# A change to a kernel

A Trainium2 kernel in Tile for eight cores. Each change is traced through the code before it is run; then its result is given, and at the end why.

## The inputs

From the reference program:

~~~python
D_MODEL = 1024
BATCH = 1
SEQ = 256
DEPTH = 2
MIX_WIDTH = D_MODEL
POOL_WIDTH = MIX_WIDTH // 2
POOL_WINDOWS = (2, 4, 8, 16)
N_POOL_GROUPS = len(POOL_WINDOWS)
POOL_GROUP = POOL_WIDTH // N_POOL_GROUPS
ATTN_WIDTH = MIX_WIDTH - POOL_WIDTH
HEAD_DIM = 64
N_HEADS = ATTN_WIDTH // HEAD_DIM
N_KV_HEADS = 2
GQA_GROUP = N_HEADS // N_KV_HEADS
WINDOW = 128
BLOCK = 128
Q_OFF = POOL_WIDTH
K_OFF = Q_OFF + N_HEADS * HEAD_DIM
V_OFF = K_OFF + N_KV_HEADS * HEAD_DIM
IN_WIDTH = V_OFF + N_KV_HEADS * HEAD_DIM
N_KEYS = 128
N_EXPERTS = N_KEYS * N_KEYS
PEER_HEADS = 8
PEER_TOPK = 16
D_KEY = 256
D_HALF = D_KEY // 2
PEER_CHUNK = 128
RMS_EPS = 1e-6
N_MOD = 6
kernel_name = "hybrid_pool_swa_peer_adaln_trunk"
_drawn_inputs = setup_float32
def setup_float32(seed: int = 0) -> dict:
    key = jax.random.key(0)
    ks = jax.random.split(key, 20)
    f32 = jnp.float32
    nrm = lambda k, shape, s: jax.random.normal(k, shape, f32) * s
    return {
        "x": nrm(ks[0], (BATCH, SEQ, D_MODEL), 1.0),
        "c": nrm(ks[1], (BATCH, D_MODEL), 1.0),
        "w_ada": nrm(ks[2], (DEPTH, D_MODEL, N_MOD * D_MODEL), 0.5 * D_MODEL ** -0.5),
        "b_ada": nrm(ks[3], (DEPTH, N_MOD * D_MODEL), 0.02),
        "norm1_g": 1.0 + nrm(ks[4], (DEPTH, D_MODEL), 0.05),
        "norm2_g": 1.0 + nrm(ks[5], (DEPTH, D_MODEL), 0.05),
        "w_in": nrm(ks[6], (DEPTH, D_MODEL, IN_WIDTH), D_MODEL ** -0.5),
        "pool_w": nrm(ks[7], (DEPTH, N_POOL_GROUPS, POOL_GROUP, POOL_GROUP), POOL_GROUP ** -0.5),
        "pool_scale": 1.0 + nrm(ks[8], (DEPTH, POOL_WIDTH), 0.1),
        "q_norm_g": 1.0 + nrm(ks[9], (DEPTH, HEAD_DIM), 0.05),
        "k_norm_g": 1.0 + nrm(ks[10], (DEPTH, HEAD_DIM), 0.05),
        "attn_sinks": nrm(ks[11], (DEPTH, N_HEADS), 0.5),
        "mix_norm_g": 1.0 + nrm(ks[12], (DEPTH, MIX_WIDTH), 0.05),
        "w_out": nrm(ks[13], (DEPTH, MIX_WIDTH, D_MODEL), MIX_WIDTH ** -0.5),
        "peer_wq": nrm(ks[14], (DEPTH, D_MODEL, PEER_HEADS * D_KEY), D_MODEL ** -0.5),
        "peer_subkeys": nrm(ks[15], (DEPTH, 2, N_KEYS, D_HALF), D_HALF ** -0.5),
        "peer_u": nrm(ks[16], (DEPTH, N_EXPERTS, D_MODEL), D_MODEL ** -0.5),
        "peer_v": nrm(ks[17], (DEPTH, N_EXPERTS, D_MODEL), PEER_HEADS ** -0.5),
    }
def setup_float32(seed=0):
    import zlib
    import numpy as np
    out = dict(_drawn_inputs(seed))
    spreads = {}
    factors = {'norm2_g': 3.08, 'q_norm_g': 5.081, 'k_norm_g': 5.027, 'attn_sinks': 8.0}
    for name, (base, spread) in spreads.items():
        noise = np.random.default_rng([zlib.crc32(name.encode()), seed]).standard_normal(out[name].shape)
        drawn = base * np.exp(spread * noise) if base else spread * noise
        out[name] = __import__('jax').numpy.asarray(drawn.astype(out[name].dtype))
    for name, factor in factors.items():
        out[name] = (out[name] * factor).astype(out[name].dtype)
    return out
def setup_inputs():
    return {k: jnp.asarray(v).astype(jnp.bfloat16) for k, v in setup_float32(0).items()}
~~~

## The kernel

This version passes the check below.

~~~python
import numpy as np
from concourse import mybir
import concourse.bass as bass
AF = mybir.ActivationFunctionType
ALU = mybir.AluOpType
AX = mybir.AxisListType
BF = mybir.dt.bfloat16
F32 = mybir.dt.float32
F16 = mybir.dt.float16
U32 = mybir.dt.uint32
GROUP = [list(range(8))]
EPS = 1e-6
CORES = ("core_a", "core_b", "hbm")
WINDOWS = (2, 4, 8, 16)
NT = 16
def input_shard_spec():
    return {
        "w_ada": (None, None, CORES),
        "b_ada": (None, CORES),
        "peer_wq": (None, None, CORES),
        "peer_u": (None, CORES, None),
        "peer_v": (None, CORES, None),
    }
def bf16_np(a):
    import ml_dtypes
    return np.ascontiguousarray(a).astype(ml_dtypes.bfloat16)
PAIRS = ([(0, j) for j in range(16)] + [(1, j) for j in range(8)] + [(i, j) for i in (2, 3) for j in range(5)]
         + [(i, j) for i in range(4, 8) for j in range(3)] + [(i, 0) for i in range(8, 16)])
def tables():
    p = np.arange(128)
    a = np.zeros((128, 384), np.float32)
    a[:, 0:128] = np.eye(128)
    a[:, 128:256] = 1.0
    a[:, 256:384] = p[:, None] // 64 == p[None, :] // 64
    b = np.zeros((8, 128, 648), np.float32)
    b[:, :, 384:392] = p[:, None] // NT == np.arange(8)[None, :]
    inv = np.zeros((8, 4, 2, NT), np.float32)
    key = np.arange(256)
    for r in range(8):
        for hh in range(2):
            for q in range(128):
                h, t = q // NT, 128 * hh + NT * r + q % NT
                dist = t - key
                ok = (dist >= 0) & (dist < 128)
                row = np.where(ok, -(2.0 ** -(h + 1)) * dist, -1e30)
                if hh == 0:
                    b[r, q, 0:128] = row[0:128]
                else:
                    b[r, q, 128:384] = row
            for g, w in enumerate(WINDOWS):
                for t in range(NT):
                    inv[r, g, hh, t] = 1.0 / min(128 * hh + NT * r + t + 1, w)
    hi = bf16_np(inv).astype(np.float32)
    b[:, :, 392:520] = hi.reshape(8, 1, 128)
    b[:, :, 520:648] = (inv - hi).reshape(8, 1, 128)
    c = np.zeros((128, 1280 + 720), np.float32)
    c[:, 0:256] = 15 - np.repeat(np.arange(16), 16)
    c[:, 256:1280] = np.repeat(np.arange(128), 8)
    for v in range(3):
        for k in range(16):
            c[16 * v + k, 1280 + 240 * v + 112 + k] = 1.0
    d = np.zeros((128, 312), np.uint32)
    d[:, 0:256] = 127 - np.arange(256) % 128
    d[:, 256:310] = [255 - (16 * i + j) for i, j in PAIRS]
    return bf16_np(a), bf16_np(b.reshape(8 * 128, 648)), bf16_np(c), d
class Plan:
    def __init__(self):
        self.free, self.wrote, self.last = {}, {}, 0.0
    def op(self, eng, dur, dst, srcs):
        t = self.free.get(eng, 0.0)
        for x in srcs:
            w = self.wrote.get(x.name)
            if w:
                t = max(t, w[0] + (0.0 if eng == "PE" and w[1] == "PE" else 0.19 if w[1] == "PE" else 0.14))
        end = t + dur
        self.free[eng] = end
        if dst is not None:
            self.wrote[dst.name] = (end, eng)
        self.last = max(self.last, end)
    def when(self, *aps):
        return max(self.wrote.get(a.name, (0.0,))[0] for a in aps)
def free_size(ap):
    n = 1
    for k in ap.shape[1:]:
        n *= k
    return n
class Planned:
    def __init__(self, eng, key, plan):
        self.eng, self.key, self.plan = eng, key, plan
    def __getattr__(self, name):
        fn = getattr(self.eng, name)
        def call(*a, **k):
            r = fn(*a, **k)
            aps = [x for x in list(a) + list(k.values()) if hasattr(x, "shape") and hasattr(x, "dtype")]
            if not aps:
                self.plan.op(self.key, 1.28, None, [])
                return r
            n = max(free_size(x) for x in aps[:2]) if self.key != "PE" else free_size(aps[0])
            small = all(x.dtype in (BF, F16) for x in aps[:3])
            dur = {
                "PE": 0.027 if n <= 64 else n * 0.00055,
                "ACT": 0.08 + n * 0.00082,
                "DVE": 0.065 + n * (0.00052 if small else 0.00104),
                "POOL": 0.1 + n * 0.0022,
            }[self.key]
            self.plan.op(self.key, dur, aps[0], aps[1:])
            return r
        return call
def run(plan, have, *gens):
    live = [[0.0, g[1] * 0.2, n, g[0], None, g[2] if len(g) > 2 else None] for n, g in enumerate(gens)]
    while live:
        able = []
        for x in live:
            if x[4] is not None:
                if not all(k in have for k in x[4]):
                    continue
                x[0] = max([x[0]] + [have[k] for k in x[4]])
                x[4] = None
            able.append(x)
        assert able, "nothing can go on"
        x = min(able, key=lambda x: (max([x[0]] + [plan.free.get(e, 0.0) for e in (x[5] or ())]) + x[1], x[2]))
        plan.last = x[0]
        try:
            r = next(x[3])
        except StopIteration:
            live.remove(x)
            continue
        x[0] = plan.last
        if isinstance(r, list):
            x[4] = r
def kernel(tc, ins, outs):
    nc = tc.nc
    out = outs[0]
    a_np, b_np, c_np, d_np = tables()
    a_d = nc.inline_tensor(a_np, name="a_tab")
    b_d = nc.inline_tensor(b_np, name="b_tab")
    c_d = nc.inline_tensor(c_np, name="c_tab")
    d_d = nc.inline_tensor(d_np, name="d_tab")
    pid = nc.partition_id()
    with (
        tc.sbuf_pool(name="const", bufs=1) as cp,
        tc.sbuf_pool(name="wts", bufs=1) as wp,
        tc.sbuf_pool(name="work", bufs=1) as sp,
        tc.psum_pool(name="psT", bufs=2) as psT,
        tc.psum_pool(name="psA", bufs=2) as psA,
        tc.psum_pool(name="psG", bufs=2) as psG,
        tc.psum_pool(name="psO", bufs=2) as psO,
    ):
        plan = Plan()
        V_, S_, P_, T_ = (Planned(e, k, plan) for e, k in (
            (nc.vector, "DVE"), (nc.scalar, "ACT"), (nc.gpsimd, "POOL"), (nc.tensor, "PE")))
        rowsA = cp.tile([20, 128], BF, name="rowsA")
        rowsB = cp.tile([60, 128], BF, name="rowsB")
        ld = ld2 = nc.sync.dma_start
        epsc = cp.tile([128, 1], F32, name="epsc")
        V_.memset(epsc[:], EPS)
        S_.preload_act_table_set("natural_log_exp_and_others")
        ld(rowsA[0:8, :], ins["c"][0].rearrange("(r f) -> r f", f=128))
        ld2(rowsA[8:20, :], ins["b_ada"].rearrange("l (r f) -> (l r) f", f=128))
        cst = cp.tile([128, 384], BF, name="cst")
        ld(cst[:], a_d[:])
        def load_rows():
            ld2(rowsB[0:16, :], ins["norm1_g"].rearrange("l (r f) -> (l r) f", f=128))
            ld2(rowsB[16:32, :], ins["norm2_g"].rearrange("l (r f) -> (l r) f", f=128))
            for l in range(2):
                ld2(rowsB[32 + 8 * l:36 + 8 * l, :], ins["mix_norm_g"][l, 0:512].rearrange("(r f) -> r f", f=128))
                ld2(
                    rowsB[36 + 8 * l:40 + 8 * l, :].rearrange("h (g d) -> h g d", g=2),
                    ins["mix_norm_g"][l, 512:1024].rearrange("(g h d) -> h g d", g=2, h=4),
                )
            ld2(rowsB[48:56, :], ins["pool_scale"].rearrange("l (r f) -> (l r) f", f=128))
            for k, nm in enumerate(("q_norm_g", "k_norm_g")):
                ld2(rowsB[56 + 2 * k:58 + 2 * k, :].rearrange("l (g d) -> l g d", g=2),
                    ins[nm][:, :].unsqueeze(1).broadcast_to([2, 2, 64]))
        xall = sp.tile([128, 2, 1024], BF, name="xall", tag="Gr0")
        xown = sp.tile([32, 1024], BF, name="xown", tag="s20")
        tab = cp.tile([128, 648], BF, name="tab")
        tabc = cp.tile([128, 2000], BF, name="tabc")
        tabd = cp.tile([128, 312], U32, name="tabd")
        sinks = cp.tile([1, 16], BF, name="sinks")
        wada, w_in, w_out, wq, vw, subk, pw, uT = {}, {}, {}, {}, {}, {}, {}, {}
        recent = []
        def big(dst, src):
            d = ld(dst, src)
            recent.append(d.ins.name)
            if len(recent) > 3:
                tc.add_manual_dep(d.ins, recent[-4], mybir.DependencyInfo(
                    mybir.DependencyClass.Sync, mybir.DependencyReason.DATA), reason="few loads in flight")
        def load_ada(l):
            wada[l] = wp.tile([128, 8, 768], BF, name="ada", tag=("vw", "ada1")[l])
            for i in range(2):
                (ld if l == 0 else big)(wada[l][:, 4 * i:4 * i + 4, :],
                    ins["w_ada"][l, 512 * i:512 * i + 512].rearrange("(c p) n -> p c n", p=128))
        def load_win(l):
            w_in[l] = wp.tile([128, 8, 1280], BF, name="w_in")
            for i in range(8):
                big(w_in[l][:, i, :], ins["w_in"][l, 128 * i:128 * i + 128])
        def load_wout(l):
            pw[l] = wp.tile([128, 4, 128], BF, name="pw")
            big(pw[l][:], ins["pool_w"][l].rearrange("g c d -> c g d"))
            w_out[l] = wp.tile([128, 8, 1024], BF, name="w_out")
            for i in range(4):
                big(w_out[l][:, i, :], ins["w_out"][l, 128 * i:128 * i + 128])
            for g in range(2):
                for i in range(2):
                    big(w_out[l][g * 64:(g + 1) * 64, 4 + 2 * i:6 + 2 * i, :],
                        ins["w_out"][l, 512 + g * 256 + 128 * i:640 + g * 256 + 128 * i].rearrange("(h d) n -> d h n", d=64))
        def load_wq(l):
            subk[l] = wp.tile([128, 2, 128], BF, name="subk")
            big(subk[l][:], ins["peer_subkeys"][l].rearrange("p n d -> n p d"))
            wq[l] = wp.tile([128, 8, 256], BF, name="wq")
            big(wq[l][:], ins["peer_wq"][l].rearrange("(c p) n -> p c n", p=128))
        def load_v(l):
            vw[l] = wp.tile([128, 16, 1024], BF, name="vw", tag="vw")
            for i in range(16):
                big(vw[l][:, i, :], ins["peer_v"][l, 128 * i:128 * i + 128])
        def load_u(l):
            uT[l] = [wp.tile([128, 1024], BF, name=f"uT{j}") for j in range(16)]
            for j in range(16):
                big(uT[l][j][:], ins["peer_u"][l, 128 * j:128 * j + 128])
        ident = cst[:, 0:128]
        ones = cst[:, 128:256]
        blk = cst[:, 256:384]
        bias = tab[:, 0:384]
        hm = tab[:, 384:392]
        iotaI = tabc[:, 0:256].rearrange("p (i k) -> p i k", k=16)
        iotaB = tabc[:, 256:1280].rearrange("p (n t) -> p n t", t=8)
        load_ada(0)
        ld(xall[:], ins["x"][0].rearrange("(k p) d -> p k d", p=128))
        for k in range(2):
            ld(xown[NT * k:NT * k + NT, :], ins["x"][0, bass.ds(pid * NT + 128 * k, NT), :])
        load_rows()
        ld(tab[:], b_d[bass.ds(pid * 128, 128), :])
        ld(sinks[:], ins["attn_sinks"].rearrange("l h -> (l h)")[None, :])
        load_win(0)
        load_wout(0)
        load_wq(0)
        big(tabc[:], c_d[:])
        big(tabd[:], d_d[:])
        load_u(0)
        id16t = cp.tile([128, 128], F16, name="id16")
        V_.tensor_copy(id16t[:], ident)
        id16 = id16t[:]
        sm = cp.tile([128, 20], F32, name="sm")
        pt = psT.tile([128, 1024], BF, name="pt")
        T_.transpose(pt[:, 0:20], rowsA[:, :], ident[0:20, 0:20])
        V_.tensor_copy(sm[:], pt[:, 0:20])
        cond = cp.tile([128, 8], F16, name="cond")
        ce = cp.tile([128, 8], F32, name="ce")
        V_.tensor_scalar(ce[:], sm[:, 0:8], -1.0, 80.0, op0=ALU.mult, op1=ALU.min)
        S_.activation(ce[:], ce[:], AF.Exp)
        V_.tensor_scalar_add(ce[:], ce[:], 1.0)
        V_.reciprocal(ce[:], ce[:])
        V_.tensor_mul(cond[:], ce[:], sm[:, 0:8])
        smB = cp.tile([128, 60], F32, name="smB")
        qkg = cp.tile([128, 2], F32, name="qkg")
        def small_rows():
            pt = psT.tile([128, 1024], BF, name="pt")
            T_.transpose(pt[:, 0:60], rowsB[:, :], ident[0:60, 0:60])
            V_.tensor_copy(smB[:], pt[:, 0:60])
            V_.scalar_tensor_tensor(qkg[:], smB[:, 56:58], 0.125, smB[:, 58:60], op0=ALU.mult, op1=ALU.mult)
        n1g = lambda l: smB[:, 8 * l:8 + 8 * l]
        n2g = lambda l: smB[:, 16 + 8 * l:24 + 8 * l]
        mixg = lambda l: smB[:, 32 + 8 * l:40 + 8 * l]
        psc = lambda l: smB[:, 48 + 4 * l:52 + 4 * l]
        def either(dst, src, bias=0.0):
            n = free_size(dst)
            fast = 0.00052 if src.dtype in (BF, F16) else 0.00104
            (V_.tensor_copy if plan.free["DVE"] + n * fast + bias < plan.free["ACT"] + n * 0.00082 else S_.copy)(dst, src)
        def rsqrt(dst, src, scale):
            S_.activation(dst, src, AF.Ln, bias=epsc[:], scale=scale)
            S_.activation(dst, dst, AF.Exp, scale=-0.5)
        def exchange(dst, dst_ap, src_ap, stream, **kw):
            with tc.collective(replica_groups=GROUP, shared_outs=[dst], sems=1, stream=stream) as cc:
                (recv,) = cc.sems
                n = cc.remote_dma_broadcast_einops(dst_ap, src_ap, remote_sem=recv, **kw)
                cc.wait_inc(recv, n, acquire=[dst])
            n = free_size(src_ap)
            plan.wrote[dst.name] = (plan.when(src_ap) + (2.2 if n < 512 else 2.6 if n < 2048 else 4.0), "DMA")
        GATHER = dict(repeat="R p f -> S p R f")
        A2A = dict(rearrange="R p S f -> S p R f")
        mod = {}
        def do_mod(l, *keys):
            if keys:
                yield list(keys)
            pm = psG.tile([128, 512], F32, name="pg")
            for m in range(6):
                for k in range(8):
                    T_.matmul(pm[:, m:m + 1], wada[l][:, k, m * 128:(m + 1) * 128], cond[:, k:k + 1],
                              start=(k == 0), stop=(k == 7))
            if l == 0:
                small_rows()
            mown = cp.tile([128, 6], F32, name=f"mown{l}")
            V_.tensor_add(mown[:], pm[:, 0:6], sm[:, 8 + 6 * l:14 + 6 * l])
            md = cp.tile([128, 8, 6], F32, name=f"mod{l}")
            exchange(md[:], md[:], mown[:], "mod", **GATHER)
            have["md", l] = plan.when(md[:])
            yield [("md", l)]
            mf = md[:].rearrange("p r f -> p (r f)")
            A1 = cp.tile([128, 8], F32, name=f"A1_{l}")
            A2 = cp.tile([128, 8], F32, name=f"A2_{l}")
            V_.scalar_tensor_tensor(A1[:], mf[:, 8:16], 1.0, n1g(l), op0=ALU.add, op1=ALU.mult)
            V_.scalar_tensor_tensor(A2[:], mf[:, 32:40], 1.0, n2g(l), op0=ALU.add, op1=ALU.mult)
            mod[l] = dict(B1=mf[:, 0:8], A1=A1[:], g1=mf[:, 16:24], B2=mf[:, 24:32], A2=A2[:], g2=mf[:, 40:48])
            have["mod", l] = plan.when(A2[:])
            yield
        def bc(ap, n):
            return ap.unsqueeze(2).broadcast_to([128, ap.shape[1], n])
        H = [dict(), dict()]
        qz = cp.tile([128, 2, 2, 4, NT], F16, name="qz")
        P_.memset(qz[:], 0.0)
        have = {("hz", 0, 0): 0.0, ("hz", 0, 1): 0.0}
        def new_hz(hh):
            hz = sp.tile([128, 9, 8, NT], F16, name=f"hz{hh}", tag=f"hx{hh}")
            H[hh]["hz"] = hz
            return hz
        def tables_for(name):
            S_.preload_act_table_set(name)
        E = mybir.EngineType
        ssq = cp.tile([128, 2], F32, name="ssq")
        rx = cp.tile([128, 2], F32, name="rx")
        xn = sp.tile([128, 2, 1024], F16, name="xn", tag="ge0")
        S_.activation(xn[:, 0, :], xall[:, 0, :], AF.Square, accum_out=ssq[:, 0:1])
        V_.scalar_tensor_tensor(xn[:, 1, :], xall[:, 1, :], 1.0, xall[:, 1, :], op0=ALU.mult, op1=ALU.mult,
                                accum_out=ssq[:, 1:2])
        rsqrt(rx[:], ssq[:], 1.0 / 1024)
        for k in range(2):
            V_.tensor_scalar_mul(xn[:, k, :], xall[:, k, :], rx[:, k:k + 1])
        pt = psT.tile([128, 1024], BF, name="pt")
        for c in range(8):
            T_.transpose(pt[:, 32 * c:32 * c + 32], xown[:, 128 * c:128 * c + 128], ident[0:32, 0:32])
        x0 = sp.tile([128, 8, 2, NT], F32, name="x0")
        V_.tensor_copy(x0[:].rearrange("p c h t -> p (c h t)"), pt[:, 0:256])
        inv = cp.tile([128, 4, 2, NT], F32, name="inv")
        sinkr = cp.tile([128, 2], F32, name="sinkr")
        scs = {}
        for hh in range(2):
            scs[hh] = cp.tile([128, 257], F32, name=f"sc{hh}")
        def sinks_prep():
            P_.tensor_add(inv[:].rearrange("p g a t -> p (g a t)"), tab[:, 392:520], tab[:, 520:648])
            pg = psG.tile([128, 512], F32, name="pg")
            T_.matmul(pg[:, 0:16], ones[0:1, :], sinks[:], start=True, stop=True)
            sinkp = cp.tile([128, 2, 8], F32, name="sinkp")
            V_.tensor_mul(sinkp[:], pg[:, 0:16].rearrange("p (a h) -> p a h", h=8),
                          hm.unsqueeze(1).broadcast_to([128, 2, 8]))
            V_.reduce_sum(sinkr[:], sinkp[:], axis=AX.X)
            yield
        def h_first(hh):
            hz = new_hz(hh)
            pt = psT.tile([128, 1024], F16, name="pt")
            for c in range(8):
                T_.transpose(pt[:, 128 * c:128 * c + 128], xn[:, hh, c * 128:(c + 1) * 128], id16)
            for c in range(8):
                src = pt[:, 128 * c:128 * c + 128].rearrange("p (r t) -> p r t", t=NT)
                if hh == 0:
                    V_.tensor_scalar(hz[:, 1:9, c, :], src, mod[0]["A1"][:, c:c + 1], mod[0]["B1"][:, c:c + 1],
                                     op0=ALU.mult, op1=ALU.add)
                else:
                    S_.activation(hz[:, 1:9, c, :], src, AF.Identity, bias=mod[0]["B1"][:, c:c + 1],
                                  scale=mod[0]["A1"][:, c:c + 1])
            yield
        def norm_mod(xt, A, B, hs_out, key, bank):
            n = xt.shape[2]
            tk = 0 if key == "b" else key
            sq = sp.tile([128, 8, n], BF, name=f"sq{key}", tag=f"sq{tk}")
            S_.activation(sq[:], xt, AF.Square)
            xa = sp.tile([128, 8, n], F32, name=f"xa{key}", tag=f"xa{tk}")
            V_.tensor_mul(xa[:], xt, bc(A, n))
            yield
            p = bank()
            for c in range(8):
                T_.matmul(p[:, 0:n], ones, sq[:, c, :], start=(c == 0), stop=(c == 7))
            yield
            r = sp.tile([128, n], F32, name=f"rstd{key}", tag=f"rstd{tk}")
            rsqrt(r[:], p[:, 0:n], 1.0 / 1024)
            yield
            V_.tensor_mul(xa[:], xa[:], r[:].unsqueeze(1).broadcast_to([128, 8, n]))
            for i, h in enumerate(hs_out):
                V_.tensor_add(h, xa[:, :, NT * i:NT * i + NT], bc(B, NT))
            yield
        KT, VT = {}, {}
        def M(l, hs):
            nh, a = len(hs), hs[0]
            N = NT * nh
            key = "b" if nh == 2 else str(a)
            tk = a
            for hh in hs:
                yield [("hz", l, hh)]
            W = w_in[l]
            turn = [0]
            def bank():
                turn[0] += 1
                if nh == 2 and turn[0] % 2:
                    return psA.tile([128, 512], F32, name="pa")
                if l == 1 and a == 0:
                    return psO.tile([128, 512], F32, name="po")
                return psG.tile([128, 512], F32, name="pg")
            hw = sp.tile([128, 8, nh, 2, NT], F16, name=f"hw{key}", tag=f"hw{tk}")
            for i, hh in enumerate(hs):
                hz = H[hh]["hz"]
                if hh == 0:
                    P_.memset(hz[:, 0], 0.0)
                    edge = sp.tile([128, 8, NT], F16, name="edge")
                    V_.tensor_copy(edge[:], hz[:, 8])
                    H[0]["edge"] = edge
                else:
                    V_.tensor_copy(hz[:, 0], H[0]["edge"][:])
                V_.tensor_copy(hw[:, :, i], hz[:, bass.ds(pid, 2), :, :].rearrange("p s c t -> p c s t"))
            b1 = bank()
            for i, hh in enumerate(hs):
                for c in range(8):
                    T_.matmul(b1[:, 128 * i:128 * i + 128], W[:, c, 1024:1152], H[hh]["hz"][:, 1:9, c, :],
                              start=(c == 0), stop=(c == 7))
            sqk = sp.tile([128, 128 * nh], BF, name=f"sqk{key}", tag=f"sqk{tk}")
            S_.activation(sqk[:], b1[:, 0:128 * nh], AF.Square)
            plan.last = plan.free["PE"]
            yield
            b3, k0, p0 = (bank(), 0, 256) if nh == 2 else (b1, 320, 192)
            q0, s0 = 128 * nh, 128 * nh + 4 * N if nh == 2 else 448
            for hg in range(4):
                if hg == 2:
                    yield
                    T_.matmul(b3[:, k0:k0 + 128 * nh], blk, sqk[:], start=True, stop=True)
                for c in range(8):
                    for g in range(2):
                        o = 512 + 256 * g + 64 * hg
                        T_.matmul(b1[64 * g:64 * g + 64, q0 + N * hg:q0 + N * hg + N], W[:, c, o:o + 64], hw[:, c, :, 1, :],
                                  start=(c == 0), stop=(c == 7))
            rk = sp.tile([128, 128 * nh], F32, name=f"rk{key}", tag=f"rk{tk}")
            rsqrt(rk[:], b3[:, k0:k0 + 128 * nh], 1.0 / 64)
            yield
            for g in range(2):
                ss = slice(64 * g, 64 * g + 64)
                V_.tensor_copy(qz[ss, a:a + nh, g], b1[ss, q0:q0 + 4 * N].rearrange("p (h i t) -> p i h t", h=4, t=NT))
            kt_ = sp.tile([128, 128 * nh], F16, name=f"KT{key}", tag=f"KT{tk}")
            V_.scalar_tensor_tensor(kt_[:], b1[:, 0:128 * nh], qkg[:, l:l + 1], rk[:], op0=ALU.mult, op1=ALU.mult)
            for i, hh in enumerate(hs):
                KT[hh] = kt_[:, 128 * i:128 * i + 128]
            sqz = sp.tile([128, nh, 2, 4, NT], BF, name=f"sqz{key}", tag=f"sqz{tk}")
            S_.activation(sqz[:].rearrange("p i g h t -> p i (g h t)"), qz[:, a:a + nh].rearrange("p i g h t -> p i (g h t)"),
                          AF.Square)
            for g in range(4):
                for c in range(8):
                    T_.matmul(b3[:, p0 + 2 * N * g:p0 + 2 * N * g + 2 * N] if nh == 2 else b3[:, p0 + 32 * g:p0 + 32 * g + 32],
                              W[:, c, 128 * g:128 * g + 128],
                              hw[:, c].rearrange("p i s t -> p (i s t)"), start=(c == 0), stop=(c == 7))
            yield
            for i, hh in enumerate(hs):
                T_.matmul(b1[:, s0 + i:s0 + i + 1], sqz[:, i].rearrange("p g h t -> p (g h t)"), ones[:, 0:1],
                          start=True, stop=True)
            rr = sp.tile([128, nh], F32, name=f"rr{key}", tag=f"rr{tk}")
            rsqrt(rr[:], b1[:, s0:s0 + nh], 1.0 / 64)
            b4 = bank()
            off = {hs[0]: 0, hs[-1]: 128 * (nh - 1)}
            for hh in hs[::-1]:
                for kh in range(hh + 1):
                    T_.matmul(b4[:, off[hh] + 128 * kh:off[hh] + 128 * kh + 128], qz[:, hh].rearrange("p g h t -> p (g h t)"),
                              KT[kh], start=True, stop=True)
            pT = sp.tile([128, 4, nh, 32], F32, name=f"pT{key}", tag="pT")
            S_.copy(pT[:].rearrange("p g i t -> p (g i t)"), b3[:, p0:p0 + 8 * N])
            a2 = sp.tile([128, 4, nh, 32], F32, name=f"a2{key}", tag="a2")
            a4 = sp.tile([128, 4, nh, 32], F32, name=f"a4{key}", tag="a4")
            P_.tensor_add(a2[:, :, :, 1:32], pT[:, :, :, 1:32], pT[:, :, :, 0:31])
            P_.tensor_add(a4[:, 1:4, :, 3:32], a2[:, 1:4, :, 3:32], a2[:, 1:4, :, 1:30])
            P_.tensor_add(a2[:, 2:4, :, 7:32], a4[:, 2:4, :, 7:32], a4[:, 2:4, :, 3:28])
            P_.tensor_add(a4[:, 3, :, 16:32], a2[:, 3, :, 16:32], a2[:, 3, :, 8:24])
            P_.tensor_copy(a4[:, 0:3:2, :, 16:32], a2[:, 0:3:2, :, 16:32])
            P_.tensor_mul(a4[:, :, :, 16:32], a4[:, :, :, 16:32], inv[:, :, a:a + nh, :])
            pooled = sp.tile([128, 4, nh, NT], F16, name=f"pooled{key}", tag=f"pooled{tk}")
            P_.tensor_sub(pooled[:], a4[:, :, :, 16:32], pT[:, :, :, 16:32])
            yield
            bv, v0 = (b1, 0) if nh == 2 else (b4, 256)
            for i, hh in enumerate(hs):
                for c in range(8):
                    T_.matmul(bv[:, v0 + 128 * i:v0 + 128 * i + 128], W[:, c, 1152:1280], H[hh]["hz"][:, 1:9, c, :],
                              start=(c == 0), stop=(c == 7))
            vT = sp.tile([128, 128 * nh], F16, name=f"vT{key}", tag=f"vT{tk}")
            S_.copy(vT[:], bv[:, v0:v0 + 128 * nh])
            nmx, den, prs = {}, {}, {}
            for hh in hs[::-1]:
                nk, sc = 128 * (hh + 1), scs[hh]
                V_.tensor_copy(sc[:, nk:nk + 1], sinkr[:, l:l + 1])
                V_.scalar_tensor_tensor(sc[:, 0:nk], b4[:, off[hh]:off[hh] + nk], rr[:, hh - a:hh - a + 1],
                                        bias[:, 128 * hh:128 * hh + nk], op0=ALU.mult, op1=ALU.add)
                nmx[hh] = sp.tile([128, 1], F32, name=f"nmx{hh}")
                V_.tensor_reduce(nmx[hh][:], sc[:, 0:nk + 1], axis=AX.X, op=ALU.max, negate=True)
                yield
                prs[hh] = sp.tile([128, 257], F16, name=f"pr{hh}")
                den[hh] = sp.tile([128, 1], F32, name=f"den{hh}")
                S_.activation(prs[hh][:, 0:nk + 1], sc[:, 0:nk + 1], AF.Exp, bias=nmx[hh][:], accum_out=den[hh][:])
            vt_ = sp.tile([128, 128 * nh], F16, name=f"VT{key}", tag=f"VT{tk}")
            pt = psT.tile([128, 1024], F16, name="pt")
            for i in range(nh):
                T_.transpose(pt[:, 128 * i:128 * i + 128], vT[:, 128 * i:128 * i + 128], id16)
            S_.copy(vt_[:], pt[:, 0:128 * nh])
            for i, hh in enumerate(hs):
                VT[hh] = vt_[:, 128 * i:128 * i + 128]
            yield
            for hh in hs[::-1]:
                nk = 128 * (hh + 1)
                V_.reciprocal(den[hh][:], den[hh][:])
                V_.tensor_scalar_mul(prs[hh][:, 0:nk], prs[hh][:, 0:nk], den[hh][:])
            yield
            pt = psT.tile([128, 1024], F16, name="pt")
            prT = sp.tile([128, 128 * (2 * nh - 1 + (a if nh == 1 else 0))], F16, name=f"prT{key}", tag=f"prT{tk}")
            col, n = {}, 0
            for hh in hs[::-1]:
                for kh in range(hh + 1):
                    T_.transpose(pt[:, 128 * n:128 * n + 128], prs[hh][:, 128 * kh:128 * kh + 128], id16)
                    col[hh, kh] = 128 * n
                    n += 1
            V_.tensor_copy(prT[:, 0:128 * n], pt[:, 0:128 * n])
            yield
            y = sp.tile([128, 8, nh, NT], F32, name=f"y{key}", tag=f"y{tk}")
            yf = y[:].rearrange("p c i t -> p c (i t)")
            ysq = sp.tile([128, 8, N], BF, name=f"ysq{key}", tag=f"ysq{tk}")
            b5 = bank()
            def square_sum(hf):
                cs = slice(4 * hf, 4 * hf + 4)
                S_.activation(ysq[:, cs], yf[:, cs], AF.Square)
                V_.tensor_mul(yf[:, cs], yf[:, cs], bc(mixg(l)[:, cs], N))
            def sum_squares(hf):
                for c in range(4):
                    T_.matmul(b5[:, 384 + N * hf:384 + N * hf + N], ones, ysq[:, 4 * hf + c, :], start=(c == 0), stop=(c == 3))
            for g in range(4):
                T_.matmul(b5[:, 256 + N * g:256 + N * g + N], pw[l][:, g, :], pooled[:, g].rearrange("p i t -> p (i t)"),
                          start=True, stop=True)
            V_.tensor_mul(yf[:, 0:4], b5[:, 256:256 + 4 * N].rearrange("p (g t) -> p g t", g=4), bc(psc(l), N))
            for i, hh in enumerate(hs):
                for kh in range(hh + 1):
                    T_.matmul(b5[:, 128 * i:128 * i + 128], VT[kh], prT[:, col[hh, kh]:col[hh, kh] + 128],
                              start=(kh == 0), stop=(kh == hh))
            square_sum(0)
            for g in range(2):
                ss = slice(g * 64, g * 64 + 64)
                V_.tensor_copy(y[ss, 4:8], b5[ss, 0:128 * nh].rearrange("p (i g h t) -> p g h i t", g=2, h=4, t=NT)[:, g])
            yield
            square_sum(1)
            sum_squares(0)
            yield
            sum_squares(1)
            ry = sp.tile([128, 2 * N], F32, name=f"ry{key}", tag=f"ry{tk}")
            rsqrt(ry[:], b5[:, 384:384 + 2 * N], 1.0 / 512)
            yn = sp.tile([128, 8, N], F16, name=f"yn{key}", tag=f"yn{tk}")
            V_.tensor_mul(yn[:].rearrange("p (a c) t -> p a c t", a=2), yf.rearrange("p (a c) t -> p a c t", a=2),
                          ry[:].rearrange("p (a t) -> p a t", a=2).unsqueeze(2).broadcast_to([128, 2, 4, N]))
            yield
            b6 = bank()
            for c in range(8):
                for k in range(8):
                    T_.matmul(b6[:, N * c:N * c + N], w_out[l][:, k, c * 128:c * 128 + 128], yn[:, k, :],
                              start=(k == 0), stop=(k == 7))
            yield
            x1 = sp.tile([128, 8, nh, NT], F32, name=f"x1{key}")
            x1f = x1[:].rearrange("p c i t -> p c (i t)")
            xin = x0[:].rearrange("p c i t -> p c (i t)") if nh == 2 else H[a]["x"]
            V_.tensor_mul(x1f, b6[:, 0:8 * N].rearrange("p (c t) -> p c t", c=8), bc(mod[l]["g1"], N))
            V_.tensor_add(x1f, x1f, xin)
            for i, hh in enumerate(hs):
                H[hh]["x1"] = x1[:, :, i, :]
            yield
            h2 = {hh: sp.tile([128, 8, NT], F16, name=f"h2{hh}") for hh in hs}
            yield from norm_mod(x1f, mod[l]["A2"], mod[l]["B2"], [h2[hh][:] for hh in hs], key, bank)
            for hh in hs:
                h2a = sp.tile([128, 8, 8, NT], F16, name=f"h2a{hh}", tag=f"hx{hh}")
                exchange(h2a[:], h2a[:].rearrange("p r c t -> p r (c t)"), h2[hh][:].rearrange("p c t -> p (c t)"), f"q{hh}", **GATHER)
                H[hh]["h2a"] = h2a
                have["h2a", l, hh] = plan.when(h2a[:])
            yield
        def subkeys(l):
            pt = psT.tile([128, 1024], BF, name="pt")
            for p in range(2):
                T_.transpose(pt[:, 128 * p:128 * p + 128], subk[l][:, p, :], ident)
            subT = sp.tile([128, 256], BF, name="subT")
            S_.copy(subT[:], pt[:, 0:256])
            subk[l] = subT
            yield
        def Q(l, hh):
            yield [("h2a", l, hh)]
            s = H[hh]
            pq = psT.tile([128, 512], F32, name="pq", tag="pt")
            for p in range(2):
                for c in range(8):
                    T_.matmul(pq[:, 128 * p:128 * p + 128], wq[l][:, c, 128 * p:128 * p + 128], s["h2a"][:, :, c, :],
                              start=(c == 0), stop=(c == 7))
            qb = sp.tile([128, 2, 128], F16, name=f"qb{hh}")
            S_.copy(qb[:].rearrange("p q t -> p (q t)"), pq[:, 0:256])
            yield
            pS = psT.tile([128, 512], F32, name="pS", tag="pt")
            for p in range(2):
                T_.matmul(pS[:, 128 * p:128 * p + 128], qb[:, p], subk[l][:, 128 * p:128 * p + 128], start=True, stop=True)
            s["pS"] = pS
            yield from Ra(l, hh)
        def Ra(l, hh):
            s = H[hh]
            OP, STEP = ALU, 0.33
            sE = sp.tile([128, 2, 128], F32, name=f"sE{hh}")
            flat = lambda t: t.rearrange("p q n -> p (q n)").bitcast(U32)
            V_.scalar_tensor_tensor(flat(sE[:]), s["pS"][:, 0:256].bitcast(U32), 0xFFFFFF80, tabd[:, 0:256],
                                    op0=OP.bitwise_and, op1=OP.bitwise_or)
            yield
            tv = sp.tile([128, 2, 16], F32, name=f"tv{hh}")
            s2 = sp.tile([128, 2, 128], F32, name=f"s2{hh}", tag=f"s2{hh}")
            for p in range(2):
                V_.max(tv[:, p, 0:8], sE[:, p])
            yield
            for p in range(2):
                V_.match_replace(s2[:, p], tv[:, p, 0:8], sE[:, p], -1e30)
            yield
            for p in range(2):
                V_.max(tv[:, p, 8:16], s2[:, p])
            yield
            cand = sp.tile([128, 54], F32, name=f"cand{hh}")
            u, w = tv[:, 0], tv[:, 1]
            V_.tensor_scalar_add(cand[:, 0:16], w, u[:, 0:1])
            V_.tensor_scalar_add(cand[:, 16:24], w[:, 0:8], u[:, 1:2])
            V_.tensor_tensor(cand[:, 24:34].rearrange("p (i j) -> p i j", i=2), u[:, 2:4].unsqueeze(2).broadcast_to([128, 2, 5]),
                             w[:, 0:5].unsqueeze(1).broadcast_to([128, 2, 5]), op=OP.add)
            V_.tensor_tensor(cand[:, 34:46].rearrange("p (i j) -> p i j", i=4), u[:, 4:8].unsqueeze(2).broadcast_to([128, 4, 3]),
                             w[:, 0:3].unsqueeze(1).broadcast_to([128, 4, 3]), op=OP.add)
            V_.tensor_scalar_add(cand[:, 46:54], u[:, 8:16], w[:, 0:1])
            ti = sp.tile([128, 2, 16], U32, name=f"ti{hh}")
            V_.tensor_single_scalar(flat(ti[:]), flat(tv[:]), 127, op=OP.bitwise_and)
            yield
            cE = sp.tile([128, 54], F32, name=f"cE{hh}")
            V_.scalar_tensor_tensor(cE[:].bitcast(U32), cand[:].bitcast(U32), 0xFFFFFF00, tabd[:, 256:310],
                                    op0=OP.bitwise_and, op1=OP.bitwise_or)
            tif = sp.tile([128, 2, 16], F16, name=f"tif{hh}")
            S_.activation(tif[:], ti[:], AF.Copy, bias=127.0, scale=-1.0)
            yield
            bv = sp.tile([128, 16], F32, name=f"bv{hh}")
            c2 = sp.tile([128, 54], F32, name=f"c2{hh}")
            V_.max(bv[:, 0:8], cE[:])
            yield
            V_.match_replace(c2[:], bv[:, 0:8], cE[:], -1e30)
            yield
            V_.max(bv[:, 8:16], c2[:])
            yield
            ku = sp.tile([128, 2, 16], U32, name=f"ku{hh}")
            V_.tensor_scalar(ku[:, 0, :], bv[:].bitcast(U32), 255, 4, op0=OP.bitwise_and, op1=OP.logical_shift_right)
            V_.tensor_single_scalar(ku[:, 1, :], bv[:].bitcast(U32), 15, op=OP.bitwise_and)
            nb = sp.tile([128, 1], F32, name=f"nb{hh}")
            V_.tensor_scalar_mul(nb[:], bv[:, 0:1], -1.0 if (l, hh) == (1, 0) else -0.5)
            yield
            kf = sp.tile([128, 2, 16], F16, name=f"kf{hh}")
            V_.tensor_copy(kf[:], ku[:])
            th = sp.tile([128, 2, 16], F32, name=f"th{hh}")
            if (l, hh) == (1, 0):
                S_.activation(th[:, 0, :], bv[:], AF.Exp, bias=nb[:])
            else:
                S_.activation(th[:, 0, :], bv[:], AF.Tanh, bias=nb[:], scale=0.5)
            yield
            L = sp.tile([128, 2, 16, 16], F16, name=f"L{hh}")
            pk = sp.tile([128, 3, 16], F16, name=f"pk{hh}")
            gs = sp.tile([128, 1], F32, name=f"gs{hh}")
            for p in range(2):
                V_.tensor_tensor(L[:, p], kf[:, p, :].unsqueeze(1).broadcast_to([128, 16, 16]), iotaI, op=OP.is_equal)
            if (l, hh) != (1, 0):
                V_.tensor_scalar(th[:, 1, :], th[:, 0, :], -1.0, 1.0, op0=OP.mult, op1=OP.add)
            yield
            V_.tensor_mul(L[:, 0], L[:, 0], tif[:, 0, :].unsqueeze(2).broadcast_to([128, 16, 16]))
            if (l, hh) != (1, 0):
                V_.reciprocal(th[:, 1, :], th[:, 1, :])
            V_.tensor_mul(L[:, 1], L[:, 1], tif[:, 1, :].unsqueeze(2).broadcast_to([128, 16, 16]))
            if (l, hh) != (1, 0):
                V_.scalar_tensor_tensor(th[:, 0, :], th[:, 0, :], 1.0, th[:, 1, :], op0=OP.add, op1=OP.mult)
            yield
            with nc.allow_low_precision("indices below 128 are exact"):
                V_.reduce_sum(pk[:, 0, :], L[:, 0].rearrange("p i k -> p k i"), axis=AX.X)
                V_.reduce_sum(gs[:], th[:, 0, :], axis=AX.X)
                V_.reduce_sum(pk[:, 1, :], L[:, 1].rearrange("p i k -> p k i"), axis=AX.X)
            V_.reciprocal(gs[:], gs[:])
            yield
            V_.tensor_scalar_mul(pk[:, 2, :], th[:, 0, :], gs[:])
            yield
            pt = psT.tile([128, 1024], F16, name="pt")
            T_.transpose(pt[0:48, 0:128], pk[:].rearrange("p a k -> p (a k)"), id16)
            pkS = sp.tile([48, 128], F16, name=f"pkS{hh}")
            V_.tensor_copy(pkS[:], pt[0:48, 0:128])
            pkR = sp.tile([48, 8, NT], F16, name=f"pkR{hh}")
            exchange(pkR[:], pkR[:], pkS[:].rearrange("p (s t) -> p s t", t=NT), f"k{hh}", **A2A)
            s["pkR"] = pkR
            have["pkR", l, hh] = plan.when(pkR[:])
            yield
        def Rb(l, hh):
            yield [("pkR", l, hh)]
            s = H[hh]
            pkR = s["pkR"]
            pX = psT.tile([128, 512], F32, name="pX", tag="pt")
            for v in range(3):
                for h in range(8):
                    o = 1280 + 240 * v + 112 - 16 * h
                    T_.matmul(pX[:, NT * v:NT * v + NT], tabc[0:48, o:o + 128], pkR[:, h, :], start=(h == 0), stop=(h == 7))
            pkT = sp.tile([128, 3, NT], F16, name=f"pkT{hh}")
            V_.tensor_copy(pkT[:].rearrange("p a t -> p (a t)"), pX[:, 0:3 * NT])
            yield
            Gs = sp.tile([128, 128, NT], F16, name=f"Gs{hh}", tag=f"Gs{hh}")
            for b in range(2):
                oh1 = sp.tile([128, 128, 8], F16, name="oh1", bufs=2)
                oh2 = sp.tile([128, 128, 8], F16, name="oh2", bufs=2)
                tb = lambda a: pkT[:, a, 8 * b:8 * b + 8].unsqueeze(1).broadcast_to([128, 128, 8])
                V_.tensor_tensor(oh1[:], iotaB, tb(0), op=ALU.is_equal)
                yield
                V_.tensor_tensor(oh2[:], iotaB, tb(1), op=ALU.is_equal)
                yield
                V_.tensor_mul(oh1[:], oh1[:], tb(2))
                yield
                pool, name = ((psO, "po"), (psG, "pg"))[hh]
                pGs = []
                for bb in range(2):
                    pG = pool.tile([128, 512], F32, name=name)
                    for q in range(4):
                        t = 4 * bb + q
                        T_.matmul(pG[:, 128 * q:128 * q + 128], oh2[:, :, t], oh1[:, :, t], start=True, stop=True)
                    pGs.append(pG)
                yield
                for bb in range(2):
                    t0 = 8 * b + 4 * bb
                    either(Gs[:, :, t0:t0 + 4], pGs[bb][:].rearrange("p (q n) -> p n q", q=4))
                    yield
            Gr = sp.tile([128, 8, 16, NT], F16, name=f"Gr{hh}")
            exchange(Gr[:], Gr[:].rearrange("p r i t -> p r (i t)"), Gs[:].rearrange("p (s i) t -> p s (i t)", i=16),
                     f"g{hh}", **A2A)
            s["Gr"] = Gr
            have["Gr", l, hh] = plan.when(Gr[:])
            yield
        def U(l):
            for j in range(16):
                if l == 0:
                    pt = psG.tile([128, 1024], BF, name="pu", tag="pg")
                else:
                    pt = psT.tile([128, 1024], BF, name="pt")
                for c in range(8):
                    T_.transpose(pt[:, 128 * c:128 * c + 128], uT[l][j][:, 128 * c:128 * c + 128], ident)
                either(uT[l][j][:], pt[:], 1.5)
                have["u", l, j] = plan.when(uT[l][j][:])
                plan.last = max(plan.free["PE"], have["u", l, j] - 1.5)
                yield
        def A(l, hh, stop=None):
            yield [("h2a", l, hh)]
            s = H[hh]
            ge = sp.tile([128, 16, 128], F16, name=f"ge{hh}", tag=f"ge{hh}")
            pas = []
            def gelu():
                jj, pa = pas.pop(0)
                S_.activation(ge[:, 4 * jj:4 * jj + 4, :].rearrange("p j t -> p (j t)"), pa[:], AF.Gelu)
            for jj in range(4):
                pa = psA.tile([128, 512], F32, name="pa")
                for q in range(4):
                    j = 4 * jj + q
                    yield [("u", l, j)]
                    for c in range(8):
                        T_.matmul(pa[:, 128 * q:128 * q + 128], uT[l][j][:, 128 * c:128 * c + 128], s["h2a"][:, :, c, :],
                                  start=(c == 0), stop=(c == 7))
                    yield
                pas.append((jj, pa))
                if stop is not None and jj == 1:
                    yield [stop]
                while pas and (stop is None or jj > 0):
                    gelu()
            s["ge"] = ge
            have["ge", l, hh] = plan.last
            yield
        def gating(l, hh):
            yield [("Gr", l, hh), ("ge", l, hh)]
            s = H[hh]
            ge = s["ge"]
            for i in range(4):
                gv = ge[:, 4 * i:4 * i + 4, :].rearrange("p j (r t) -> p j r t", t=NT)
                V_.tensor_mul(gv, gv, s["Gr"][:, :, 4 * i:4 * i + 4, :].rearrange("p r j t -> p j r t"))
                yield
            have["gate", l, hh] = plan.last
        def O(l, hh):
            yield [("gate", l, hh), ("ge", l, 1)]
            s = H[hh]
            ge = s["ge"]
            oS = sp.tile([128, 8, 8, NT], F16, name=f"oS{hh}", tag=f"Gs{hh}")
            for c0, c1 in ((0, 4), (4, 6), (6, 8)):
                po = psO.tile([128, 512], F32, name="po")
                for c in range(c0, c1):
                    for j in range(16):
                        T_.matmul(po[:, 128 * (c - c0):128 * (c - c0) + 128], vw[l][:, j, 128 * c:128 * c + 128], ge[:, j, :],
                                  start=(j == 0), stop=(j == 15))
                    if c < c1 - 1:
                        yield
                either(oS[:, :, c0:c1, :].rearrange("p s c t -> p c s t"),
                     po[:, 0:128 * (c1 - c0)].rearrange("p (c s t) -> p c s t", c=c1 - c0, t=NT))
                yield
            oR = sp.tile([128, 8, 8, NT], F16, name=f"oR{hh}", tag=f"hx{hh}")
            exchange(oR[:], oR[:].rearrange("p r c t -> p r (c t)"), oS[:].rearrange("p s c t -> p s (c t)"), f"o{hh}", **A2A)
            s["oR"] = oR
            have["oR", l, hh] = plan.when(oR[:])
            yield
        def N(l, hh):
            yield [("oR", l, hh), ("mod", l)]
            s = H[hh]
            oR = s["oR"]
            pf = psG.tile([128, 512], F32, name="pg")
            for r in range(8):
                T_.matmul(pf[:, 0:128], id16, oR[:, r].rearrange("p c t -> p (c t)"), start=(r == 0), stop=(r == 7))
            x2 = sp.tile([128, 8, NT], F32, name=f"x2{hh}")
            V_.tensor_mul(x2[:], pf[:, 0:128].rearrange("p (c t) -> p c t", c=8), bc(mod[l]["g2"], NT))
            V_.tensor_add(x2[:], x2[:], s["x1"])
            s["x"] = x2[:]
            yield
            if l == 0:
                hn = sp.tile([128, 8, NT], F16, name=f"hn{hh}")
                yield from norm_mod(x2[:], mod[1]["A1"], mod[1]["B1"], [hn[:]], hh, lambda: psG.tile([128, 512], F32, name="pg"))
                hz = new_hz(hh)
                exchange(hz[:, 1:9], hz[:, 1:9].rearrange("p r c t -> p r (c t)"), hn[:].rearrange("p c t -> p (c t)"),
                         f"h{hh}", **GATHER)
                have["hz", 1, hh] = plan.when(hz[:])
            else:
                xb = sp.tile([128, 8, NT], BF, name=f"xb{hh}")
                V_.tensor_copy(xb[:], x2[:])
                yield
                pt = psT.tile([128, 1024], BF, name="pt")
                for c in range(8):
                    T_.transpose(pt[0:NT, 128 * c:128 * c + 128], xb[:, c, :], ident)
                xo = sp.tile([NT, 1024], BF, name="xo", tag=f"xo{hh}")
                V_.tensor_copy(xo[:], pt[0:NT, :])
                s["xo"] = xo
                fin = wp.tile([NT, 8, 1024], BF, name=f"fin{hh}", tag=("w_in", "w_out")[hh])
                exchange(fin[:], fin[:], xo[:], f"h{hh}", **GATHER)
                ld(out[0, 128 * hh:128 * hh + 128].rearrange("(r p) d -> p r d", p=NT), fin[:])
            yield
        LNEXP, GELU = "natural_log_exp_and_others", "gelu_and_others"
        with tc.manual_schedule(engines={E.PE, E.Activation, E.DVE}):
            def do(*steps):
                for f, *a in steps:
                    f(*a)
                yield
            def after(*keys):
                yield list(keys)
            def mark(key, delay):
                have[key] = max(plan.free.values()) + delay
                yield
            def at(t):
                have["at", t] = t
                yield [("at", t)]
            def clock0():
                plan.free = {k: 29.5 for k in ("PE", "ACT", "DVE", "POOL")}
                plan.wrote = {}
                plan.last = 29.5
                have["hz", 0, 0] = have["hz", 0, 1] = 29.5
            go = lambda *gens: run(plan, have, *gens)
            go((do_mod(0), 0))
            go((h_first(0), 0))
            go((h_first(1), 0))
            clock0()
            both = ("h2a", 0, 0), ("h2a", 0, 1)
            mixed = ("h2a", 1, 1)
            D, P, U_ = ("DVE",), ("PE",), ("PE", "ACT")
            go(
                (M(0, (0, 1)), 0), (chain(after(("h2a", 0, 0)), subkeys(0)), 0), (Q(0, 0), 1, D),
                (chain(after(("hz", 0, 0)), sinks_prep()), 1),
                (chain(after(*both), do((tables_for, GELU), (load_v, 0), (load_ada, 1), (load_win, 1), (load_wout, 1))), -9),
                (chain(after(("pkR", 0, 1)), do((load_wq, 1))), -9),
                (Q(0, 1), 2, D),
                (chain(at(43.0), U(0)), 3, ("PE",)),
                (chain(A(0, 0), A(0, 1), do((tables_for, LNEXP), (load_u, 1)), mark("u1", 5.0)), 4, P),
                (do_mod(1, ("ge", 0, 1)), 1, P),
                (Rb(0, 0), 0, D), (Rb(0, 1), 2, D), (gating(0, 0), -1, D), (gating(0, 1), 2, D),
                (chain(O(0, 0), O(0, 1), do((load_v, 1))), 3, P),
                (N(0, 0), -1), (N(0, 1), 0), (chain(after(("mod", 1), ("oR", 0, 0)), subkeys(1)), 1),
                (M(1, (0,)), 0), (M(1, (1,)), 1),
                (Q(1, 0), 1, D), (chain(after(("hz", 1, 0), "u1"), U(1)), 3, ("PE",)),
                (chain(A(1, 0, mixed), A(1, 1)), 4, P),
                (chain(after(mixed), do((tables_for, GELU))), -9),
                (Q(1, 1), 2, D),
                (Rb(1, 0), 0, D), (Rb(1, 1), 2, D), (gating(1, 0), -1, D), (gating(1, 1), 2, D),
                (chain(O(1, 0), O(1, 1)), 3, P),
                (N(1, 0), -1), (N(1, 1), -1),
            )
def first(gen, n):
    for _ in range(n):
        yield next(gen)
def chain(*gens):
    for g in gens:
        yield from g
~~~

## The check

Each version is built for the chip and then run in the instruction-level simulator with its race detector on. The run must end, and the outputs must be finite and agree with the reference within bounds. A version can fail by a data race, a semaphore race, a deadlock, NaN or inf, wrong values, a read of memory that it has not written, or a refusal by the build. The simulator fills memory that was never written with NaN and refuses most reads of bytes that still belong to an earlier tile. Tile gives a tile its slot at its first write; tiles of one tag take their slots in the order in which the code first writes them, while other ready work may be reordered; a deadlock over slots is found when the kernel is built. The race detector takes semaphore waits and drains, with what follows from them, as order. Queue order serves between TensorE's matmuls and transposes, except in the row-tile case below; on another engine it does not order a compute instruction's write after an earlier compute instruction's read, whatever the distance. It also counts as data races, when nothing orders them, two engines on one PSUM bank and 32-partition quadrant, reads included; two matmuls from different row tiles of one tiling mode into one bank and quadrant; and two Pool instructions in which different Q7 cores both read or both write the same 16 partitions, the cores being counted from each operand's start partition. A wait on an engine's compute instruction covers its earlier compute instructions. Most reads of SBUF or PSUM bytes last written under another tensor's name are refused, padding included.

## Change 1, to the kernel above

~~~diff
--- before.py
+++ after.py
@@ -469,7 +469,7 @@
             pooled = sp.tile([128, 4, nh, NT], F16, name=f"pooled{key}", tag=f"pooled{tk}")
             P_.tensor_sub(pooled[:], a4[:, :, :, 16:32], pT[:, :, :, 16:32])
             yield
-            bv, v0 = (b1, 0) if nh == 2 else (b4, 256)
+            bv, v0 = b1, 0
             for i, hh in enumerate(hs):
                 for c in range(8):
                     T_.matmul(bv[:, v0 + 128 * i:v0 + 128 * i + 128], W[:, c, 1152:1280], H[hh]["hz"][:, 1:9, c, :],
@@ -514,11 +514,12 @@
             y = sp.tile([128, 8, nh, NT], F32, name=f"y{key}", tag=f"y{tk}")
             yf = y[:].rearrange("p c i t -> p c (i t)")
             ysq = sp.tile([128, 8, N], BF, name=f"ysq{key}", tag=f"ysq{tk}")
+            ym = sp.tile([128, 8, N], F32, name=f"ym{key}", tag=f"xa{tk}")
             b5 = bank()
             def square_sum(hf):
                 cs = slice(4 * hf, 4 * hf + 4)
                 S_.activation(ysq[:, cs], yf[:, cs], AF.Square)
-                V_.tensor_mul(yf[:, cs], yf[:, cs], bc(mixg(l)[:, cs], N))
+                V_.tensor_mul(ym[:, cs], yf[:, cs], bc(mixg(l)[:, cs], N))
             def sum_squares(hf):
                 for c in range(4):
                     T_.matmul(b5[:, 384 + N * hf:384 + N * hf + N], ones, ysq[:, 4 * hf + c, :], start=(c == 0), stop=(c == 3))
@@ -542,7 +543,7 @@
             ry = sp.tile([128, 2 * N], F32, name=f"ry{key}", tag=f"ry{tk}")
             rsqrt(ry[:], b5[:, 384:384 + 2 * N], 1.0 / 512)
             yn = sp.tile([128, 8, N], F16, name=f"yn{key}", tag=f"yn{tk}")
-            V_.tensor_mul(yn[:].rearrange("p (a c) t -> p a c t", a=2), yf.rearrange("p (a c) t -> p a c t", a=2),
+            V_.tensor_mul(yn[:].rearrange("p (a c) t -> p a c t", a=2), ym[:].rearrange("p (a c) t -> p a c t", a=2),
                           ry[:].rearrange("p (a t) -> p a t", a=2).unsqueeze(2).broadcast_to([128, 2, 4, N]))
             yield
             b6 = bank()
@@ -864,7 +865,7 @@
                 (chain(O(0, 0), O(0, 1), do((load_v, 1))), 3, P),
                 (N(0, 0), -1), (N(0, 1), 0), (chain(after(("mod", 1), ("oR", 0, 0)), subkeys(1)), 1),
                 (M(1, (0,)), 0), (M(1, (1,)), 1),
-                (Q(1, 0), 1, D), (chain(after(("hz", 1, 0), "u1"), U(1)), 3, ("PE",)),
+                (Q(1, 0), 0, D), (chain(after(("hz", 1, 0), "u1"), U(1)), 3, ("PE",)),
                 (chain(A(1, 0, mixed), A(1, 1)), 4, P),
                 (chain(after(mixed), do((tables_for, GELU))), -9),
                 (Q(1, 1), 2, D),
~~~

### Trace

1. The hunks, in order.
 - V projection: for nh == 1 the target moves from b4 columns 256:384 to b1 columns 0:128. For nh == 2 it was already b1, 0.
 - New SBUF tile ym, [128, 8, N] F32, tag `xa{tk}`, one buffer.
 - `square_sum` writes its product to ym instead of in place on yf.
 - yn reads ym instead of yf.
 - `(Q(1, 0), 0, D)`: the priority goes from 1 to 0, which moves instruction order.

2. Which live values of b1 does V overwrite when nh = 1, N = 16? Columns are K 0:128, q 128:192, pool 192:320, k-sums 320:448, and s0 at 448. K is read by `S_.activation(sqk[:], b1[:, 0:128 * nh], AF.Square)` and by `kt_`, both traced before V. The pool columns are read by the pT copy and 448 by the rr rsqrt, also before. V's `start=(c == 0)` clears bits over the whole bank, as the Trainium skill's PSUM page states, but every other b1 group has stopped by then. No value is lost.

3. Is there a bank collision between PE writing b1 and ACT or DVE reading it? These are accesses to one tile, so Tile places the waits. V now lies in a different bank from the scores in b4, so the vT copy and the DVE score read no longer share one.

4. b1 now lives until the vT copy, past b4's first write. Two buffers serve each tag and PE is under `manual_schedule`. Could a foreign tile of that tag land between b1 and the V matmuls? If that tile's slot cannot come free either, a later tile would wait for b1's release, while that release sits behind it on PE: a deadlock.
 - M(1,(1,)) uses "pg". N(0,1) also uses pg, but its exchange gives `("hz", 1, 1)`, so its tiles come before. Rb(1,1) waits for pkR, which follows M's h2a. N(1,·) is later, and U(1) takes psT. Its tiles are b1, b4, b5, b6 and `norm_mod`'s p: b5 waits for vT, which needs nothing of b5. Closed.
 - M(1,(0,)) uses "po". Rb(1,0) is later, but O(0,1) also takes "po", in three tiles at c = 0, 4, 6.

5. Does O(0,1) open a po tile after M(1,(0,)) opens b1? By the Plan, one c is 16 matmuls × 0.0704 = 1.13 us. Call the end of O(0,0) time 0; O(0,1) follows in the chain, provided gating(0,1) is ready. Gating(0,1) trails gating(0,0) by roughly one Rb, about 5 us, against O(0,0)'s 9 us. The third tile opens near 6.8 us, plus about 0.9 us for N(0,0) and subkeys on PE: 7.7 us. M(1,(0,)) needs hz: the O(0,0) copy 0.5, exchange 2.6 (1024 elements), pf and x2 about 1.5, the norm chain about 2.3, exchange 2.2: about 9.1 us. So the third tile opens first, by something over 1 us. Then b1 takes the other slot and b4 waits only for O's last copy, which M does not hold. The estimate is not exact; a late O(0,1) would reopen the deadlock.

6. M(0,(0,1)) is untouched by the V hunk: there b1 and b4 are psA, b3 and b5 psG, as printed.

7. Who writes ym before yn reads it? `square_sum(0)` writes chunks 0:4 and `square_sum(1)` 4:8, all 8 × N columns, under the name ym. yn views the same [128, 8, N] as a=2, c=4, so shapes agree. The mixg product was not wanted in yf by anything except yn, and Square still reads the unscaled yf. Operands are SBUF F32 on VectorE, with the gain broadcast as before: legal.

8. Can ym and xa block each other in one buffer? M's own xa is first written in `norm_mod`, after yn is traced and without anything of ym waiting on it. For tag xa0, N(0,0) finishes its xa before hz(1,0) is exchanged, hence before M(1,(0,)); xa1 likewise with N(0,1). At l = 1, N calls no norm. The sizes match: 1024 bytes for key b, 512 for one half, so no growth.

9. Does Q(1,0)'s priority hurt? Its psT tiles are each written and read out within one step: pq to qb, pS to sE through `yield from Ra`, pt to pkS. None is held over a yield. Its SBUF names carry hh = 0, and Rb(1,0) moves earlier, further from Rb(1,1)'s oh1 and oh2. The Exp in Ra also tends to come sooner relative to the GELU table. M(1,(1,)) loses a little DVE preference only.

10. Weighing: values, gains and SBUF lifetimes hold. The riskiest new access is the V matmul into b1 under the "po" tag; it is closed by O's last tile opening before `yield [("hz", l, hh)]` lets M start, on an estimated margin. The forecast is a pass, with a slot deadlock as the remaining way to fail.

Verdict before the run: it passes the check (chance of passing: 75 in 100).

### Result

The version deadlocked.

~~~text
concourse.bass_interp.DeadlockException: Deadlock detected!
Tile hz1_2200 (needed by I-2202, InstRemoteDMABroadcastHostgenTriggerAnt from kernel.py::274) is waiting for a slot of tag 'hx1' of pool 'work' (bufs=1); all of that tag's slots are held by oR1_2050.
Tile vw_2056 (needed by I-2057, InstDMACopy from kernel.py::184) is waiting for a slot of tag 'vw' (without tag= or offset=, a tile's tag is its name) of pool 'wts' (bufs=1); all of that tag's slots are held by vw_756.
Tile h2a0_2462 (needed by I-2463, InstRemoteDMABroadcastHostgenTriggerAnt from kernel.py::274) is waiting for a slot of tag 'hx0' of pool 'work' (bufs=1); all of that tag's slots are held by hz0_1826.
Tile po_2009 (needed by I-2010, InstMatmult from kernel.py::93) is waiting for a slot of tag 'po' (without tag= or offset=, a tile's tag is its name) of pool 'psO' (bufs=2); all of that tag's slots are held by po_1871, po_1950.
If the tiles on a line above must be live at the same time, raise bufs= for their tag or give some of them another tag.
Core 0, ins I-2023, InstMatmult from kernel.py::93 deadlocked waiting for instruction I-2010, InstMatmult from kernel.py::93 to start in instruction I-2023
Core 0, ins I-2024, InstMatmult from kernel.py::93 deadlocked waiting for instruction I-2023, InstMatmult from kernel.py::93 to start in instruction I-2024
Core 0, ins I-2032, InstMatmult from kernel.py::93 deadlocked waiting for instruction I-2031, InstMatmult from concourse/kernels/
~~~

## Trying a fix

po_2009, first written by I-2010, is b4 of M(1,(0,)): counting back 121 names from it, plus one O(0,1) tile with 16 matmuls, gives po_1871 as b1. po_1950 is likely O(0,1)'s last tile, with c = 6 traced and c = 7 not. Neither slot can come free: c = 7 and the V matmuls stand behind I-2010 on PE, whose order is manual. `bv, v0 = b1, 0` set it off by giving b1 a PE use after b4's first write. Step 4 asked this; step 5 wrongly held that O's open tile would release itself. The remaining lines follow, and the message is cut. For a half alone, give b1 no PE use after b4 opens; b4 columns 256:384 are free. This also applies to M(1,(1,)) on "pg".

~~~diff
--- before.py
+++ after.py
@@ -470,5 +470,5 @@
             P_.tensor_sub(pooled[:], a4[:, :, :, 16:32], pT[:, :, :, 16:32])
             yield
-            bv, v0 = b1, 0
+            bv, v0 = (b1, 0) if nh == 2 else (b4, 256)
             for i, hh in enumerate(hs):
                 for c in range(8):
~~~

After b4 opens, only reads on ACT and DVE keep b1, and none needs b4, so b1's slot comes free while O's tile stays open. V stays clear of the scores at columns 0:256, as in the passing kernel. ym and the new priority of Q(1,0) remain. The tags xa0 and xa1 are written in turn without a cycle. The risk left is a slot wait under the shifted order, which the first deadlock could have hidden; it looks small. Chance of passing: 87 in 100.

The patched version passed the check.

The run confirms that V back in `b4` removes the slot deadlock; the patched version was not run on a chip. It cures the fault but takes back the V hunk whole, since for `nh == 2` that hunk changed nothing: the `vT` copy and the DVE score read share a bank again. That `M(1, (1,))` on "pg" needed mending is not proven; nor were `ym` and `Q(1, 0)`'s priority tested alone.

## Why change 1 failed

The message and the code give the deciding rule: a tag with `bufs=2` has two slots, and under `tc.manual_schedule` a PE instruction that waits for a slot holds every later one. Before the change V went to `b4`, so `b1`'s last readers, `rr` and the `pT` copy, needed nothing of `b4`, and one slot came free even with `O(0, 1)`'s tile half filled.

On a chip. The build stops while the instructions are being ordered, so no program exists and nothing reaches a chip.

The trace in hindsight. Step 4 named the mechanism and the right pair of users, but step 5 closed it falsely: "So the third tile opens first, by something over 1 us." That rested on a rough clock, 7.7 us against 9.1 us, and the order of the ids contradicts it. Opening the third tile first would not have been enough; its c = 7 matmuls had to be issued before `b4`'s as well.

The printed code showed this: `M` yields several times between `b1` and `b4`, `O` yields with a tile open at `if c < c1 - 1:`, two slots serve both, and no `yield [...]` orders `O(0, 1)` against `M(1, (0,))`. Step 10 repeated the false closure ("closed by O's last tile opening before" M starts); it kept the deadlock as the remaining risk, but the forecast was still a pass at 75. The patched version needs no such clock, because `b1` has no PE use after `b4` opens.

To carry over. When a change lengthens a PSUM tile's life past the first write of another tile of its tag, count the tiles that interleaved generators can hold open across a yield, half-filled ones included. Close the deadlock by an order that the code imposes, by giving one of the tiles another tag, or by leaving the older tile no use on PE, and none that needs the newer one, after the newer one opens, not by a rough clock with a margin of about 1 us.
